# A change to a kernel

A Trainium2 kernel in Tile for eight cores. Each change is traced through the code before it is run; then its result is given, and at the end why.

## The inputs

From the reference program:

~~~python
D_MODEL = 1024
BATCH = 1
SEQ = 512
DEPTH = 2
N_MIXERS = 2
SSM_GROUP = 16
SSM_GROUPS = D_MODEL // SSM_GROUP
SSM_STATE = 64
CONV_WIDTH = 3
FFN_HIDDEN = ((8 * D_MODEL + 3 * 256 - 1) // (3 * 256)) * 256
N_SSM_LAYERS = (DEPTH + 1) // 2
N_CONV_LAYERS = DEPTH // 2
RMS_EPS = 1e-6
DT_MIN = 1e-3
DT_MAX = 1e-1
kernel_name = "hybrid_s5_shortconv_adaln"
~~~

The reference program's inputs, by name, type and shape, before any split over the cores:

~~~text
x: bfloat16 [1, 512, 1024]
c: bfloat16 [1, 1024]
norm1_g: bfloat16 [2, 1024]
norm2_g: bfloat16 [2, 1024]
w_ada: bfloat16 [2, 1024, 6144]
b_ada: bfloat16 [2, 6144]
ssm_a_re: bfloat16 [1, 64, 64]
ssm_a_im: bfloat16 [1, 64, 64]
ssm_log_step: bfloat16 [1, 64]
ssm_b_re: bfloat16 [1, 64, 64, 16]
ssm_b_im: bfloat16 [1, 64, 64, 16]
ssm_c_re: bfloat16 [1, 64, 16, 64]
ssm_c_im: bfloat16 [1, 64, 16, 64]
ssm_d: bfloat16 [1, 1024]
ssm_w_out: bfloat16 [1, 1024, 2048]
conv_w_in: bfloat16 [1, 1024, 3072]
conv_w: bfloat16 [1, 3, 1024]
conv_w_out: bfloat16 [1, 1024, 1024]
w_ffn_in: bfloat16 [2, 1024, 5632]
w_ffn_out: bfloat16 [2, 2816, 1024]
final_g: bfloat16 [1024]
~~~

## The kernel

This version passes the check below.

~~~python
from contextlib import ExitStack
import concourse.bass as bass
from concourse import mybir
F32 = mybir.dt.float32
BF16 = mybir.dt.bfloat16
AF = mybir.ActivationFunctionType
ALU = mybir.AluOpType
D = 1024
L = 512
H = 2
TH = L // H
FS = 352
FT = (128, 128, 96)
T = 8
NC = L // T
CH = NC // H
MAGIC = 12582912.0
TWO_PI = 6.283185307179586
C1 = 6.28125
C2 = 0.0019350051879882812
C3 = TWO_PI - C1 - C2
EPS = 1e-6
def input_shard_spec():
    c = ("core_a", "core_b", "hbm")
    return {
        "conv_w_out": (None, None, c),
        "w_ffn_out": (None, None, c),
        "ssm_a_re": (None, c, None),
        "ssm_a_im": (None, c, None),
        "ssm_log_step": (None, c),
        "ssm_b_re": (None, c, None, None),
        "ssm_b_im": (None, c, None, None),
        "ssm_c_re": (None, c, None, None),
        "ssm_c_im": (None, c, None, None),
        "ssm_d": (None, c),
        "conv_w": (None, None, c),
        "norm1_g": (None, c),
        "norm2_g": (None, c),
        "final_g": (c,),
    }
def kernel(tc, ins, outs):
    nc = tc.nc
    out = outs[0]
    v, s, g, te, sy = nc.vector, nc.scalar, nc.gpsimd, nc.tensor, nc.sync
    with (
        tc.sbuf_pool(name="const", bufs=1) as cp,
        tc.sbuf_pool(name="wts", bufs=1) as wp,
        tc.sbuf_pool(name="xch", bufs=1) as xp,
        tc.psum_pool(name="ps", bufs=8) as pp,
        ExitStack() as stack,
        tc.manual_schedule(),
    ):
        ep_cm = tc.sbuf_pool(name="early", bufs=1)
        ep = ep_cm.__enter__()
        def psum(shape, dt=F32, name="ps"):
            return pp.tile(shape, dt, name=name, tag="ps")
        ident_f = cp.tile([128, 128], F32, name="ident_f")
        ident = cp.tile([128, 128], BF16, name="ident")
        ones_f = cp.tile([128, 128], F32, name="ones_f")
        ones_b = cp.tile([128, 1], BF16, name="ones_b")
        mhalf = cp.tile([128, 4], F32, name="mhalf")
        mult = cp.tile([128, 74], F32, name="mult")
        BS = ep.tile([128, 2, 9, 4, 2, 16], BF16, name="BS")
        CC = ep.tile([128, 2, 9, 4, 2, 16], BF16, name="CC")
        KB = ep.tile([128, 8, 128], BF16, name="KB")
        U32 = mybir.dt.uint32
        v.memset(ones_f[:], 1.0)
        g.affine_select(out=ident_f[:], in_=ones_f[:], pattern=[[1, 128]], compare_op=ALU.is_equal,
                        fill=0.0, base=0, channel_multiplier=-1)
        g.iota(mult[:, 0:9], pattern=[[1, 9]], base=0, channel_multiplier=0, allow_small_or_imprecise_dtypes=True)
        g.iota(mult[:, 10:74], pattern=[[8, 64]], base=0, channel_multiplier=0, allow_small_or_imprecise_dtypes=True)
        v.memset(mult[:, 9:10], 0.5)
        v.memset(ones_b[:], 1.0)
        pair_f = cp.tile([2, 128], F32, name="pair_f")
        pair = cp.tile([2, 128], BF16, name="pair")
        g.affine_select(out=pair_f[:], in_=ones_f[0:2, :], pattern=[[1, 128]], compare_op=ALU.is_ge,
                        fill=0.0, base=0, channel_multiplier=-64)
        g.affine_select(out=pair[:], in_=pair_f[:], pattern=[[-1, 128]], compare_op=ALU.is_ge,
                        fill=0.0, base=63, channel_multiplier=64)
        magic_c = cp.tile([128, 2], F32, name="magic_c")
        v.memset(magic_c[:, 0:1], MAGIC)
        v.memset(magic_c[:, 1:2], -MAGIC)
        g.memset(CC[:].rearrange("p a b c d e -> p (a b c d e)").bitcast(U32), 0)
        v.memset(mhalf[:], -0.5)
        eps_c = cp.tile([128, 1], F32, name="eps_c")
        v.memset(eps_c[:], EPS)
        v.memset(BS[:].rearrange("p a b c d e -> p (a b c d e)").bitcast(U32), 0)
        v.tensor_copy(out=ident[:], in_=ident_f[:])
        ls24 = cp.tile([2, 4], BF16, name="ls24")
        s.dma_start(out=ls24[:], in_=ins["ssm_log_step"][0].rearrange("(q e) -> e q", e=2))
        warm = cp.tile([128, 1], F32, name="warm")
        s.activation(out=warm[:], in_=ones_f[:, 0:1], func=AF.Exp)
        rowsC = cp.tile([8, 128], BF16, name="rowsC")
        rowsA = cp.tile([14, 128], BF16, name="rowsA")
        rowsD = cp.tile([7, 128], BF16, name="rowsD")
        colS = cp.tile([128, 2, 4], BF16, name="colS")
        xo = wp.tile([128, 4, 128], BF16, name="xo")
        Bri = cp.tile([128, 2, 4, 16], BF16, name="Bri")
        Cin = ep.tile([128, 2, 64], BF16, name="Cin")
        xv = ins["x"][0].rearrange("(t p) d -> p t d", p=128)
        wada = wp.tile([128, 6, 8, 128], BF16, name="wada")
        wada1 = wp.tile([128, 8, 768], BF16, name="wada1")
        adav = ins["w_ada"].rearrange("l (k p) (m c) -> p l m k c", p=128, m=6)
        adav1 = ins["w_ada"][1].rearrange("(k p) n -> p k n", p=128)
        def load_ada(m, after=False):
            if after:
                g.memset(wada[:, m, 0, 0:1], 0.0)
            sy.dma_start(out=wada[:, m], in_=adav[:, 0, m, :, bass.ds(own, 128)])
        def load_ada1():
            for k in (0, 4):
                sy.dma_start(out=wada1[:, k : k + 4, :], in_=adav1[:, k : k + 4, bass.ds(pid * 768, 768)])
        sy.dma_start(out=colS[:, 1, :], in_=ins["ssm_a_im"][0].rearrange("(q e) p -> (e p) q", e=2))
        sy.dma_start(out=colS[:, 0, :], in_=ins["ssm_a_re"][0].rearrange("(q e) p -> (e p) q", e=2))
        s.dma_start(out=rowsC[:], in_=ins["c"].rearrange("o (k p) -> (o k) p", p=128))
        sy.dma_start(out=Bri[:, 0], in_=ins["ssm_b_re"][0].rearrange("(q e) p h -> (e p) q h", e=2))
        s.dma_start(out=Bri[:, 1], in_=ins["ssm_b_im"][0].rearrange("(q e) p h -> (e p) q h", e=2))
        wglu = wp.tile([128, 8, 2, 128], BF16, name="wglu")
        wfi = [wp.tile([128, 8, 2, FS], BF16, name="wfi0"), None]
        wfo = [wp.tile([128, 8, 3, 128], BF16, name="wfo0"), None]
        def load_fo(l, kt, after=False, eng=sy):
            r = FT[kt]
            if after:
                g.memset(wfo[l][0:r, 0, kt, 0:1], 0.0)
            ov = ins["w_ffn_out"][l].rearrange("(r f) c -> f r c", r=8)
            eng.dma_start(out=wfo[l][0:r, :, kt, :], in_=ov[kt * 128 : kt * 128 + r])
        load_fo(0, 0, eng=s)
        pid = sy.partition_id()
        own = pid * 128
        sy.dma_start(out=xo[:], in_=xv[:, :, bass.ds(own, 128)])
        load_ada(0)
        load_ada(1)
        for r, nm in enumerate(("ssm_c_re", "ssm_c_im")):
            g.dma_start(out=Cin[:, r, :], in_=ins[nm][0].rearrange("g h p -> (g h) p"))
        pid_g = g.partition_id()
        g.dma_start(
            out=rowsA[0:6, :],
            in_=ins["b_ada"][0].rearrange("(m c) -> m c", m=6)[:, bass.ds(pid_g * 128, 128)],
        )
        g.dma_start(out=rowsA[6:8, :], in_=ins["norm1_g"][:, :])
        g.dma_start(out=rowsA[8:14, :], in_=ins["b_ada"][1].rearrange("(b c) -> b c", c=128)[bass.ds(pid_g * 6, 6), :])
        g.dma_start(out=rowsD[0:2, :], in_=ins["norm2_g"][:, :])
        g.dma_start(out=rowsD[2:3, :], in_=ins["ssm_d"][:, :])
        g.dma_start(out=rowsD[3:6, :], in_=ins["conv_w"][0])
        g.dma_start(out=rowsD[6:7, :], in_=ins["final_g"].rearrange("(o c) -> o c", o=1))
        gv = ins["ssm_w_out"][0].rearrange("(k p) (m c) -> p k m c", p=128, m=2)
        wci = wp.tile([128, 8, 3, 128], BF16, name="wci")
        wco = wp.tile([128, 8, 128], BF16, name="wco")
        def load_fi(l, m, after=False, ks=(0, 4)):
            fv = ins["w_ffn_in"][l].rearrange("(k p) (m c) -> p k m c", p=128, m=2)
            for k in ks:
                if after:
                    g.memset(wfi[l][:, k, m, 0:1], 0.0)
                sy.dma_start(out=wfi[l][:, k : k + 4, m, :], in_=fv[:, k : k + 4, m, bass.ds(pid * FS, FS)])
        cvv = ins["conv_w_in"][0].rearrange("(k p) (m c) -> p k m c", p=128, m=3)
        def load_ci(m):
            g.memset(wci[:, 0, m, 0:1], 0.0)
            sy.dma_start(out=wci[:, :, m, :], in_=cvv[:, :, m, bass.ds(own, 128)])
        def load_co():
            g.memset(wco[:, 0, 0:1], 0.0)
            sy.dma_start(out=wco[:], in_=ins["conv_w_out"][0].rearrange("(k p) c -> p k c", p=128))
        src, dst, names = {}, {}, []
        def xbuf(n, ss, ds_, dt, share=None, ssrc=None):
            names.append(n)
            src[n] = ssrc if ssrc is not None else xp.tile(ss, dt, name=f"s_{n}")
            dst[n] = dst[share] if share else xp.tile(ds_, dt, name=f"d_{n}")
        xbuf("s0", [128, 4], [128, 8, 4], F32)
        xbuf("md0", [128, 1], [128, 8, 1], F32)
        xbuf("md1", [128, 6], [128, 8, 6], F32)
        for h in range(H):
            for n, sh in (("y", None), ("x1", None), ("x2", None), ("cv", "y"), ("x3", "x1")):
                xbuf(f"{n}{h}", [128, TH], [128, 8, TH], BF16, share=sh and f"{sh}{h}")
            for i in range(1, 4):
                xbuf(f"s{i}{h}", [128, 2], [128, 8, 2], F32)
            for l in range(2):
                for i in range(3):
                    xbuf(f"a{l}{i}{h}", [FT[i], TH], [FT[i], 8, TH], BF16, share=f"a0{i}{h}" if l else None)
            xbuf(f"sf{h}", [128, 2], [128, 8, 2], F32)
            xbuf(f"fin{h}", [128, 256], [128, 8, 256], BF16)
        uniq = list({id(t): t for t in dst.values()}.values())
        with tc.collective(replica_groups=[list(range(8))], sems=len(names),
                           shared_outs=[t[:] for t in uniq]) as cc:
            sem = dict(zip(names, cc.sems))
            def send(n):
                inc = cc.remote_dma_broadcast_einops(dst[n][:], src[n][:], remote_sem=sem[n], repeat="R p f -> S p R f")
                cc.wait_inc(sem[n], inc, acquire=[dst[n][:]])
            def t4(name, shape=(128, 4), dt=F32):
                return cp.tile(list(shape), dt, name=name)
            psB = psum([128, 4])
            te.matmul(psB[:], lhsT=pair[:], rhs=ls24[:], start=True, stop=True)
            dt = t4("dt")
            s.activation(out=dt[:], in_=psB[:], func=AF.Exp)
            lri = t4("lri", (128, 3, 4))
            v.tensor_scalar_mul(out=lri[:, 1], in0=colS[:, 1], scalar1=1.0 / TWO_PI)
            v.tensor_copy(out=lri[:, 2], in_=colS[:, 1])
            v.tensor_scalar_min(out=lri[:, 0], in0=colS[:, 0], scalar1=-1e-4)
            psC = psum([128, 8], BF16)
            te.transpose(psC[:], rowsC[:], ident[0:8, 0:8])
            tc8, hc8 = t4("tc8", (128, 8)), t4("hc8", (128, 8))
            cact = t4("cact", (128, 8), BF16)
            sqd, den, lrid = t4("sqd", (128, 3, 4)), t4("den"), t4("lrid", (128, 2, 4))
            xt = t4("xt", (128, 2, 4))
            v.tensor_tensor(out=sqd[:], in0=lri[:], in1=lri[:], op=ALU.mult)
            v.tensor_tensor(out=xt[:], in0=lri[:, 0:2], in1=dt[:].unsqueeze(1).to_broadcast([128, 2, 4]), op=ALU.mult)
            v.tensor_tensor(out=den[:], in0=sqd[:, 0], in1=sqd[:, 2], op=ALU.add)
            xx, th = xt[:, 0], xt[:, 1]
            kk, rn = t4("kk"), t4("rn")
            v.tensor_scalar_add(out=kk[:], in0=th, scalar1=MAGIC)
            v.reciprocal(out=den[:], in_=den[:])
            v.scalar_tensor_tensor(out=rn[:], in0=kk[:], scalar=-MAGIC, in1=th, op0=ALU.add, op1=ALU.subtract)
            earg = t4("earg", (128, 4, 9))
            v.tensor_tensor(out=earg[:], in0=mult[:, 0:9].unsqueeze(1).to_broadcast([128, 4, 9]),
                            in1=xx.unsqueeze(2).to_broadcast([128, 4, 9]), op=ALU.mult)
            tnh, mag = t4("tnh"), t4("mag", (128, 4, 9))
            s.activation(out=tnh[:], in_=xx, func=AF.Tanh, scale=0.5)
            s.activation(out=mag[:], in_=earg[:], func=AF.Exp)
            s.activation(out=tc8[:], in_=psC[:], func=AF.Tanh, scale=0.5)
            s.activation(out=hc8[:], in_=psC[:], func=AF.Copy, scale=0.5)
            ang = ep.tile([128, 2, 4, 10], F32, name="ang")
            rnd = ep.tile([128, 2, 4, 10], F32, name="rnd")
            ang2 = ep.tile([128, 4, 64], F32, name="ang2")
            rnd2 = ep.tile([128, 4, 64], F32, name="rnd2")
            WB, Bb = t4("WB", (128, 2, 4, 16)), t4("Bb", (128, 2, 4, 16))
            m1, m2 = t4("m1", (128, 2, 4, 16)), t4("m2", (128, 2, 4, 16))
            om, am0, ss = t4("om"), t4("am0"), t4("ss")
            def qb(a):
                return a.unsqueeze(1).unsqueeze(3).to_broadcast([128, 2, 4, 16])
            v.tensor_tensor(out=ang[:, 0], in0=mult[:, 0:10].unsqueeze(1).to_broadcast([128, 4, 10]),
                            in1=rn[:].unsqueeze(2).to_broadcast([128, 4, 10]), op=ALU.mult)
            v.tensor_tensor(out=lrid[:], in0=lri[:, 0:3:2], in1=den[:].unsqueeze(1).to_broadcast([128, 2, 4]), op=ALU.mult)
            v.tensor_scalar(out=om[:], in0=tnh[:], scalar1=-1.0, scalar2=1.0, op0=ALU.mult, op1=ALU.add)
            v.tensor_scalar_add(out=ang[:, 1], in0=ang[:, 0], scalar1=-0.25)
            v.tensor_tensor(out=m1[:], in0=Bri[:], in1=qb(lrid[:, 0]), op=ALU.mult)
            v.tensor_scalar_add(out=rnd[:], in0=ang[:], scalar1=MAGIC)
            v.reciprocal(out=om[:], in_=om[:])
            v.tensor_tensor(out=m2[:], in0=Bri[:], in1=qb(lrid[:, 1]), op=ALU.mult)
            v.scalar_tensor_tensor(out=ang[:], in0=rnd[:], scalar=-MAGIC, in1=ang[:], op0=ALU.add, op1=ALU.subtract)
            v.scalar_tensor_tensor(out=om[:], in0=tnh[:], scalar=2.0, in1=om[:], op0=ALU.mult, op1=ALU.mult)
            v.scalar_tensor_tensor(out=cact[:], in0=tc8[:], scalar=1.0, in1=hc8[:], op0=ALU.add, op1=ALU.mult)
            trig1 = t4("trig1", (128, 2, 4, 10))
            s.activation(out=trig1[:], in_=ang[:], func=AF.Sin, scale=6.283185)
            g.tensor_tensor(out=ang2[:], in0=mult[:, 10:74].unsqueeze(1).to_broadcast([128, 4, 64]),
                            in1=rn[:].unsqueeze(2).to_broadcast([128, 4, 64]), op=ALU.mult)
            Cin2 = ep.tile([128, 2, 2, 64], BF16, name="Cin2")
            g.tensor_copy(out=Cin2[:], in_=Cin[:].unsqueeze(2).to_broadcast([128, 2, 2, 64]))
            ssq = src["s0"]
            junk = ep.tile([128, 128], BF16, name="junk")
            for t in range(4):
                s.activation(out=junk[:], in_=xo[:, t], func=AF.Square, accum_out=ssq[:, t : t + 1])
            send("s0")
            load_ada(3, after=True)
            for m in (4, 2, 5):
                load_ada(m)
            for m in (1, 0):
                sy.dma_start(out=wglu[:, :, m, :], in_=gv[:, :, m, bass.ds(own, 128)])
            load_fi(0, 0)
            load_fi(0, 1)
            s.activation(out=rnd2[:], in_=ang2[:], func=AF.Identity, bias=magic_c[:, 0:1])
            s.activation(out=rnd2[:], in_=rnd2[:], func=AF.Identity, bias=magic_c[:, 1:2])
            g.tensor_tensor(out=ang2[:], in0=rnd2[:], in1=ang2[:], op=ALU.subtract)
            g.memset(KB[:].rearrange("p a b -> p (a b)").bitcast(U32), 0)
            v.tensor_tensor(out=WB[:, 0], in0=m1[:, 0], in1=m2[:, 1], op=ALU.add)
            v.tensor_tensor(out=WB[:, 1], in0=m1[:, 1], in1=m2[:, 0], op=ALU.subtract)
            A = t4("A", (128, 2, 4, 9))
            v.tensor_tensor(out=am0[:], in0=om[:], in1=trig1[:, 1, :, 1], op=ALU.mult)
            v.tensor_tensor(out=ss[:], in0=trig1[:, 0, :, 9], in1=trig1[:, 0, :, 9], op=ALU.mult)
            v.tensor_tensor(out=A[:], in0=trig1[:, :, :, 0:9],
                            in1=mag[:].unsqueeze(1).to_broadcast([128, 2, 4, 9]), op=ALU.mult)
            Aim, Are = A[:, 0], A[:, 1]
            v.scalar_tensor_tensor(out=am0[:], in0=ss[:], scalar=-2.0, in1=am0[:], op0=ALU.mult, op1=ALU.add)
            nAre = t4("nAre", (128, 4, 9))
            v.tensor_scalar_mul(out=nAre[:], in0=Are, scalar1=-1.0)
            v.tensor_tensor(out=m2[:], in0=WB[:], in1=qb(Aim[:, :, 1]), op=ALU.mult)
            v.tensor_tensor(out=m1[:], in0=WB[:], in1=qb(am0[:]), op=ALU.mult)
            v.tensor_tensor(out=Bb[:, 0], in0=m1[:, 0], in1=m2[:, 1], op=ALU.subtract)
            v.tensor_tensor(out=Bb[:, 1], in0=m1[:, 1], in1=m2[:, 0], op=ALU.add)
            rs0 = t4("rs0")
            p1, p2, p3, p4 = (ep.tile([128, 8, 4, 16], F32, name=f"p{i}") for i in range(1, 5))
            def bpow(a):
                return a[:, :, 0:8].rearrange("p q j -> p j q").unsqueeze(3).to_broadcast([128, 8, 4, 16])
            def bb(r):
                return Bb[:, r].unsqueeze(1).to_broadcast([128, 8, 4, 16])
            EH = [slice(0, 64), slice(64, 128)]
            v.tensor_tensor(out=p1[:], in0=bb(0), in1=bpow(Are), op=ALU.mult)
            v.tensor_tensor(out=p2[:], in0=bb(1), in1=bpow(Aim), op=ALU.mult)
            for e, ps_ in enumerate(EH):
                v.tensor_tensor(out=BS[ps_, 0, 0:8, :, e, :], in0=p1[ps_], in1=p2[ps_], op=ALU.subtract)
            v.tensor_tensor(out=p4[:], in0=bb(1), in1=bpow(Are), op=ALU.mult)
            v.tensor_tensor(out=p3[:], in0=bb(0), in1=bpow(Aim), op=ALU.mult)
            v.reduce_sum(out=rs0[:], in_=dst["s0"][:].rearrange("p r t -> p t r"), axis=mybir.AxisListType.X)
            v.tensor_scalar(out=rs0[:], in0=rs0[:], scalar1=1.0 / D, scalar2=EPS, op0=ALU.mult, op1=ALU.add)
            def heat0(n):
                ph = psum([128, 512], F32, name="ph")
                for _ in range(n):
                    te.matmul(ph[:], lhsT=ident[:], rhs=xo[:].rearrange("p a b -> p (a b)"), start=True, stop=True)
            psA = psum([128, 14], BF16)
            te.transpose(psA[:], rowsA[:], ident[0:14, 0:14])
            colA = t4("colA", (128, 21))
            s.copy(out=colA[:, 0:14], in_=psA[:])
            mods = t4("mods", (128, 12))
            def ada(m):
                pm = psum([128, 1])
                for k in range(8):
                    te.matmul(pm[:], lhsT=wada[:, m, k, :], rhs=cact[:, k : k + 1], start=(k == 0), stop=(k == 7))
                s.activation(out=mods[:, m : m + 1], in_=pm[:], func=AF.Identity, bias=colA[:, m : m + 1])
            def mod(l, m):
                return mods[:, l * 6 + m : l * 6 + m + 1]
            def aff(dst, l, m, gcol):
                gc = colA[:, gcol : gcol + 1]
                s.activation(out=dst, in_=mod(l, m), func=AF.Identity, scale=gc, bias=gc)
            ada(0)
            CT = t4("CT", (128, 2, 4, 16))
            pcs = []
            for r in (1, 0):
                pc = psum([128, 128], BF16)
                te.transpose(pc[:], Cin2[:, r].rearrange("p e c -> p (e c)"), ident[:])
                for e, ps_ in enumerate(EH):
                    pcs.append((r, e, ps_, pc[ps_].rearrange("p (q e h) -> p q e h", q=4, e=2)[:, :, e, :]))
            for r, e, ps_, a in pcs:
                s.copy(out=CT[ps_, r], in_=a)
            psD = psum([128, 7], BF16)
            te.transpose(psD[:], rowsD[:], ident[0:7, 0:7])
            ada(1)
            a0 = t4("a0", (128, 1))
            aff(a0[:], 0, 1, 6)
            s.copy(out=colA[:, 14:21], in_=psD[:])
            for r, e, ps_, a in pcs:
                s.activation(out=CC[ps_, r, 0, :, e, :], in_=a, func=AF.Copy, scale=-1.0 if r else 1.0)
            c1, c2, c3, c4 = (ep.tile([128, 8, 4, 16], F32, name=f"cc{i}") for i in range(4))
            def cpow(a):
                return a[:, :, 1:9].rearrange("p q j -> p j q").unsqueeze(3).to_broadcast([128, 8, 4, 16])
            def cb(r):
                return CT[:, r].unsqueeze(1).to_broadcast([128, 8, 4, 16])
            g.tensor_tensor(out=c3[:], in0=cb(1), in1=cpow(nAre[:]), op=ALU.mult)
            g.tensor_tensor(out=rs0[:], in0=rs0[:], in1=mhalf[:], op=ALU.pow)
            g.tensor_tensor(out=c4[:], in0=cb(0), in1=cpow(Aim), op=ALU.mult)
            for e, ps_ in enumerate(EH):
                g.tensor_tensor(out=CC[ps_, 1, 1:9, :, e, :], in0=c3[ps_], in1=c4[ps_], op=ALU.subtract)
            trig2 = ep.tile([128, 2, 4, 64], F32, name="trig2")
            sinh = ep.tile([128, 4, 64], F32, name="sinh")
            cosT, sinT = trig2[:, 1], trig2[:, 0]
            BT = ep.tile([128, 2, 8, 128], BF16, name="BT")
            def transposes(r):
                pts = []
                for j0 in range(0, 8, 4):
                    pt = psum([128, 4, 128], BF16)
                    for j in range(4):
                        te.transpose(pt[:, j, :], BS[:, r, j0 + j].rearrange("p a b c -> p (a b c)"), ident[:])
                    pts.append(pt)
                return pts
            heat0(3)
            for j, pt in enumerate(transposes(0)):
                s.copy(out=BT[:, 0, 4 * j : 4 * j + 4, :], in_=pt[:])
            heat0(3)
            for e, ps_ in enumerate(EH):
                v.tensor_tensor(out=BS[ps_, 1, 0:8, :, e, :], in0=p3[ps_], in1=p4[ps_], op=ALU.add)
            s.activation(out=sinT, in_=ang2[:], func=AF.Sin, scale=6.283185)
            s.activation(out=sinh[:], in_=ang2[:], func=AF.Sin, scale=3.1415925)
            s.activation(out=sinh[:], in_=sinh[:], func=AF.Square)
            s.activation(out=cosT, in_=sinh[:], func=AF.Copy, scale=-2.0, bias=1.0)
            pts = transposes(1)
            s.copy(out=BT[:, 1, 0:4, :], in_=pts[0][:])
            xs = t4("xs", (128, 4, 128), BF16)
            px = psum([128, 4, 128], BF16)
            for t in range(4):
                v.tensor_scalar_mul(out=xs[:, t], in0=xo[:, t], scalar1=rs0[:, t : t + 1])
                te.transpose(px[:, t, :], xs[:, t], ident[:])
            hT = ep.tile([128, T, NC], BF16, name="hT")
            s.activation(out=hT[:], in_=px[:].rearrange("p a b -> p (a b)").rearrange("p (c t) -> p t c", t=T),
                         func=AF.Identity, scale=a0[:], bias=mod(0, 0))
            v.tensor_tensor(out=c1[:], in0=cb(0), in1=cpow(Are), op=ALU.mult)
            v.tensor_copy(out=BT[:, 1, 4:8, :], in_=pts[1][:])
            v.tensor_tensor(out=c2[:], in0=cb(1), in1=cpow(Aim), op=ALU.mult)
            for e, ps_ in enumerate(EH):
                g.tensor_tensor(out=CC[ps_, 0, 1:9, :, e, :], in0=c1[ps_], in1=c2[ps_], op=ALU.subtract)
            T1 = ep.tile([128, 2, 4, NC], F32, name="T1", tag="p1")
            T2 = ep.tile([128, 2, 4, NC], F32, name="T2", tag="p2")
            Sq = [psum([128, 2, NC]) for _ in range(4)]
            for r in range(2):
                for q in range(4):
                    qs = slice(32 * q, 32 * q + 32)
                    for t in range(T):
                        te.matmul(Sq[q][:, r, :], lhsT=BT[qs, r, T - 1 - t, :], rhs=hT[qs, t, :],
                                  start=(t == 0), stop=(t == T - 1))
            rho = ep.tile([128, 2, 4, NC], F32, name="rho")
            s.copy(out=rho[:], in_=mag[:, :, 8].unsqueeze(1).unsqueeze(3).to_broadcast([128, 2, 4, NC]))
            dgd = t4("dgd", (128, 128), BF16)
            s.activation(out=dgd[:], in_=ident_f[:], func=AF.Copy, scale=colA[:, 16:17])
            for q in range(4):
                v.tensor_tensor(out=T1[:, :, q], in0=Sq[q][:], in1=cosT[:, q].unsqueeze(1).to_broadcast([128, 2, NC]), op=ALU.mult)
                v.tensor_tensor(out=T2[:, :, q], in0=Sq[q][:], in1=sinT[:, q].unsqueeze(1).to_broadcast([128, 2, NC]), op=ALU.mult)
            pk = psum([128, 8, 32], F32)
            for j in range(8):
                for q in range(4):
                    qs = slice(32 * q, 32 * q + 32)
                    for r in range(2):
                        te.matmul(pk[qs, j, :], lhsT=BS[:, r, j, q].rearrange("p a b -> p (a b)"),
                                  rhs=CC[:, r, 0, q].rearrange("p a b -> p (a b)"), start=(r == 0),
                                  stop=(r == 1 and j > 0), skip_group_check=True)
                    if j == 0:
                        te.matmul(pk[qs, 0, :], lhsT=dgd[:, qs], rhs=ident[:, qs], start=False, stop=True, skip_group_check=True)
            for q in range(4):
                qs = slice(32 * q, 32 * q + 32)
                s.copy(out=KB[qs, :, qs], in_=pk[qs])
            v.memset(rho[:, :, :, 0:1], 0.0)
            W = ep.tile([128, 2, 4, NC], F32, name="W", tag="p3")
            v.tensor_tensor(out=W[:, 0], in0=T1[:, 0], in1=T2[:, 1], op=ALU.add)
            v.tensor_tensor(out=W[:, 1], in0=T1[:, 1], in1=T2[:, 0], op=ALU.subtract)
            V = ep.tile([128, 2, 4, NC], F32, name="V", tag="p4")
            v.tensor_tensor_scan(out=V[:].rearrange("p a b c -> p (a b c)"), data0=rho[:].rearrange("p a b c -> p (a b c)"),
                                 data1=W[:].rearrange("p a b c -> p (a b c)"), initial=0.0, op0=ALU.mult, op1=ALU.add)
            for m in (3, 4, 2, 5):
                ada(m)
            s.copy(out=src["md0"][:], in_=mod(0, 3))
            send("md0")
            xr = [cp.tile([128, L], F32, name=f"xr{i}") for i in range(4)]
            px2 = psum([128, 4, 128], BF16)
            for t in range(4):
                te.transpose(px2[:, t, :], xo[:, t], ident[:])
            s.copy(out=xr[0][:], in_=px2[:].rearrange("p a b -> p (a b)"))
            Y = [psum([128, T, CH], F32, name="Y") for _ in range(H)]
            for h in range(H):
                for j in range(T):
                    te.matmul(Y[h][:, j:T, :], lhsT=KB[:, j, :], rhs=hT[:, 0 : T - j, h * CH : (h + 1) * CH],
                              start=(j == 0), stop=False, skip_group_check=True)
            s.activation(out=warm[:], in_=ones_f[:, 0:1], func=AF.Gelu_apprx_tanh)
            X = ep.tile([128, 2, 4, NC + 1], BF16, name="X")
            v.memset(X[:, :, :, 0:1], 0.0)
            U1 = [ep.tile([128, 2, 4, CH], F32, name=f"U1{h}") for h in range(H)]
            U2 = [ep.tile([128, 2, 4, CH], F32, name=f"U2{h}") for h in range(H)]
            for h in range(H):
                cs = slice(h * CH, (h + 1) * CH)
                cbt = cosT[:, :, cs].unsqueeze(1).to_broadcast([128, 2, 4, CH])
                sbt = sinT[:, :, cs].unsqueeze(1).to_broadcast([128, 2, 4, CH])
                v.tensor_tensor(out=U1[h][:], in0=V[:, :, :, cs], in1=cbt, op=ALU.mult)
                (g if h else v).tensor_tensor(out=U2[h][:], in0=V[:, :, :, cs], in1=sbt, op=ALU.mult)
                if h == 0:
                    xs_ = slice(1, 1 + CH)
                    v.tensor_tensor(out=X[:, 0, :, xs_], in0=U1[h][:, 0], in1=U2[h][:, 1], op=ALU.subtract)
                    v.tensor_tensor(out=X[:, 1, :, xs_], in0=U1[h][:, 1], in1=U2[h][:, 0], op=ALU.add)
            xs_ = slice(1 + CH, 1 + 2 * CH)
            v.tensor_tensor(out=X[:, 0, :, xs_], in0=U1[1][:, 0], in1=U2[1][:, 1], op=ALU.subtract)
            v.tensor_tensor(out=X[:, 1, :, xs_], in0=U1[1][:, 1], in1=U2[1][:, 0], op=ALU.add)
            for h in range(H):
                cs = slice(h * CH, (h + 1) * CH)
                for q in range(4):
                    qs = slice(32 * q, 32 * q + 32)
                    for t in range(T):
                        for r in range(2):
                            te.matmul(Y[h][qs, t, :], lhsT=CC[:, r, t + 1, q].rearrange("p a b -> p (a b)"),
                                      rhs=X[:, r, q, cs], start=False, stop=True, skip_group_check=True)
                s.activation(out=src[f"y{h}"][:].rearrange("p (c t) -> p t c", t=T), in_=Y[h][:],
                             func=AF.Gelu_apprx_tanh)
                send(f"y{h}")
            load_fo(0, 1, after=True)
            ep_cm.__exit__(None, None, None)
            kp = stack.enter_context(tc.sbuf_pool(name="work", bufs=2, reuse_waits="tile"))
            wl = stack.enter_context(tc.sbuf_pool(name="late", bufs=1, reuse_waits="tile"))
            wfi[1] = wl.tile([128, 8, 2, FS], BF16, name="wfi1")
            wfo[1] = wl.tile([128, 8, 3, 128], BF16, name="wfo1")
            norms = ((0, 4, 3, 14), (1, 1, 0, 7), (1, 4, 3, 15))
            g1h = cp.tile([128, 1], F32, name="g1h")
            gates = (g1h[:], mod(0, 5), mod(1, 2))
            av = cp.tile([128, 3], F32, name="av")
            gav = cp.tile([128, 3], F32, name="gav")
            shb = cp.tile([128, 3, 8], BF16, name="shb")
            xa_ = [cp.tile([128, L], F32, name=f"xa{i}") for i in range(2)]
            def norm_gain(i):
                l, ms, mb, gc = norms[i]
                aff(av[:, i : i + 1], l, ms, gc)
                s.activation(out=gav[:, i : i + 1], in_=av[:, i : i + 1], func=AF.Copy, scale=gates[i])
            def prescale(i):
                s.activation(out=xa_[i % 2][:], in_=xr[i][:], func=AF.Copy, scale=av[:, i : i + 1])
            s.activation(out=g1h[:], in_=mod(0, 2), func=AF.Copy, scale=0.5)
            norm_gain(0)
            prescale(0)
            s.activation(out=warm[:], in_=ones_f[:, 0:1], func=AF.Silu)
            v.tensor_copy(out=shb[:, 0], in_=dst["md0"][:, :, 0])
            def bias_of(w, ni, cols, b):
                pb = psum([128, len(cols)])
                v.memset(pb[:], 0.0)
                for i, (m, c0, cn) in enumerate(cols):
                    for k in range(8):
                        te.matmul(pb[0:cn, i : i + 1], lhsT=w[:, k, m, c0 : c0 + cn], rhs=shb[:, ni, k : k + 1],
                                  start=(k == 0), stop=(k == 7), skip_group_check=True)
                v.tensor_copy(out=b[:], in_=pb[:])
            fcols = [(m, 128 * i, FT[i]) for i in range(3) for m in range(2)]
            bf = [None, None]
            def heat(n):
                ph = psum([128, 512], F32, name="ph")
                for _ in range(n):
                    te.matmul(ph[:], lhsT=ident[:], rhs=wglu[:, 0:2].rearrange("p a b c -> p (a b c)"), start=True, stop=True)
            def rms_cols(sname):
                rs = kp.tile([128, 2], F32, name="rs")
                v.reduce_sum(out=rs[:], in_=dst[sname][:].rearrange("p r t -> p t r"), axis=mybir.AxisListType.X)
                v.tensor_scalar(out=rs[:], in0=rs[:], scalar1=1.0 / D, scalar2=EPS, op0=ALU.mult, op1=ALU.add)
                g.tensor_tensor(out=rs[:], in0=rs[:], in1=mhalf[:, 0:2], op=ALU.pow)
                return rs
            def rms_diag(rs):
                dg = kp.tile([128, 2, 128], F32, name="dg")
                v.tensor_tensor(out=dg[:], in0=ident_f[:].unsqueeze(1).to_broadcast([128, 2, 128]),
                                in1=rs[:].unsqueeze(2).to_broadcast([128, 2, 128]), op=ALU.mult)
                return dg
            def rms_rows(dg):
                pr = psum([128, TH])
                te.matmul(pr[:], lhsT=ones_f[:], rhs=dg[:].rearrange("p a b -> p (a b)"), start=True, stop=True)
                rb = kp.tile([128, TH], F32, name="rb")
                s.copy(out=rb[:], in_=pr[:])
                return rb
            def mm8(w, xa, c0, cn, m):
                p = psum([128, TH])
                for k in range(8):
                    te.matmul(p[0:cn], lhsT=w[:, k, m, c0 : c0 + cn], rhs=xa[:, k, :], start=(k == 0), stop=(k == 7))
                return p
            def ffn_in(l, h, xname, dg, b, hooks=(), rpos=1):
                xa = dst[xname]
                rb = None
                hooks = dict(hooks)
                def hook(k):
                    if k in hooks:
                        hooks[k]()
                ps = []
                def finish(i):
                    n = FT[i]
                    pg, pu = ps[2 * i], ps[2 * i + 1]
                    an = f"a{l}{i}{h}"
                    tg = kp.tile([128, TH], F32, name="tg")
                    v.tensor_tensor(out=tg[0:n], in0=pg[0:n], in1=rb[0:n], op=ALU.mult)
                    sg = kp.tile([128, TH], F32, name="sg")
                    s.activation(out=sg[0:n], in_=tg[0:n], func=AF.Silu, bias=b[0:n, 2 * i : 2 * i + 1])
                    tu = kp.tile([128, TH], F32, name="tu")
                    v.tensor_tensor(out=tu[0:n], in0=pu[0:n], in1=rb[0:n], op=ALU.mult)
                    hook(20 + i)
                    v.scalar_tensor_tensor(out=src[an][:], in0=tu[0:n], scalar=b[0:n, 2 * i + 1 : 2 * i + 2],
                                           in1=sg[0:n], op0=ALU.add, op1=ALU.mult)
                    send(an)
                    hook(10 + i)
                done = 0
                for j in range(6):
                    ps.append(mm8(wfi[l], xa, 128 * (j // 2), FT[j // 2], j % 2))
                    hook(j)
                    if j == rpos:
                        rb = rms_rows(dg() if callable(dg) else dg)
                    while rb is not None and 2 * done + 1 <= j:
                        finish(done)
                        done += 1
            def residual(i, pz, h):
                hs = slice(h * TH, (h + 1) * TH)
                xn, sn = f"x{i + 1}{h}", f"s{i + 1}{h}"
                xb = xa_[i % 2]
                v.scalar_tensor_tensor(out=src[xn][:], in0=pz, scalar=gav[:, i : i + 1], in1=xb[:, hs], op0=ALU.mult, op1=ALU.add)
                send(xn)
                v.scalar_tensor_tensor(out=xr[i + 1][:, hs], in0=pz, scalar=gates[i], in1=xr[i][:, hs], op0=ALU.mult, op1=ALU.add)
                sq = kp.tile([128, TH], BF16, name="sq")
                s.activation(out=sq[:], in_=xr[i + 1][:, hs], func=AF.Square)
                def stat():
                    pst = psum([128, 2])
                    for t in range(2):
                        te.matmul(pst[:, t : t + 1], lhsT=sq[:, t * 128 : t * 128 + 128], rhs=ones_b[:], start=True, stop=True)
                    s.copy(out=src[sn][:], in_=pst[:])
                    send(sn)
                return stat
            stats = []
            pgv = []
            bf[0] = cp.tile([128, 6], F32, name="bf0")
            bias_of(wfi[0], 0, fcols, bf[0])
            heat(2)
            for h in range(H):
                ya = dst[f"y{h}"]
                pg = mm8(wglu, ya, 0, 128, 1)
                pv = mm8(wglu, ya, 0, 128, 0)
                tg = kp.tile([128, TH], F32, name="tg")
                s.activation(out=tg[:], in_=pg[:], func=AF.Tanh, scale=0.5)
                mix = kp.tile([128, TH], F32, name="mix")
                v.scalar_tensor_tensor(out=mix[:], in0=tg[:], scalar=1.0, in1=pv[:], op0=ALU.add, op1=ALU.mult)
                if h == 1:
                    stats[0]()
                stats.append(residual(0, mix[:], h))
            heat(7)
            stats[1]()
            box = {}
            load_fo(0, 2, after=True)
            load_ada1()
            pid_s = s.partition_id()
            def ada1():
                pm = psum([128, 6])
                v.memset(pm[:], 0.0)
                for i in range(6):
                    for k in range(8):
                        te.matmul(pm[:, i : i + 1], lhsT=wada1[:, k, 128 * i : 128 * i + 128], rhs=cact[:, k : k + 1],
                                  start=(k == 0), stop=(k == 7), skip_group_check=True)
                v.tensor_tensor(out=src["md1"][:], in0=pm[:], in1=colA[:, 8:14], op=ALU.add)
                send("md1")
            def mods1():
                blk = dst["md1"][:].rearrange("p r i -> p (r i)").rearrange("p (m j) -> p m j", j=8)
                s.copy(out=mods[:, 6:12].unsqueeze(2), in_=blk[:, :, bass.ds(pid_s, 1)])
                for i in range(2):
                    s.copy(out=shb[:, 1 + i], in_=blk[:, 3 * i, :])
            def pre0():
                box["dg0"] = rms_diag(rms_cols("s10"))
            def next_cols(sname):
                def f():
                    box["rs1"] = rms_cols(sname)
                return f
            def next_diag():
                box["dg1"] = rms_diag(box["rs1"])
            ffn_in(0, 0, "x10", lambda: box["dg0"], bf[0],
                   [(0, pre0), (10, next_cols("s11")), (11, next_diag), (12, lambda: (load_ci(1), load_ci(2)))])
            ffn_in(0, 1, "x11", lambda: box["dg1"], bf[0],
                   [(3, ada1), (12, lambda: load_ci(0))])
            mods1()
            norm_gain(1)
            prescale(1)
            stats = []
            for h in range(H):
                po = psum([128, TH])
                for i in range(3):
                    for r in range(8):
                        te.matmul(po[:], lhsT=wfo[0][0 : FT[i], r, i, :], rhs=dst[f"a0{i}{h}"][:, r, :],
                                  start=(i == 0 and r == 0), stop=(i == 2 and r == 7))
                    if h == 1 and i == 0:
                        stats[0]()
                stats.append(residual(1, po[:], h))
                if h == 0:
                    load_co()
            bc = cp.tile([128, 3], F32, name="bc")
            dgw = cp.tile([128, 3, 128], BF16, name="dgw")
            for j in range(3):
                v.tensor_scalar_mul(out=dgw[:, j], in0=ident_f[:], scalar1=colA[:, 17 + j : 18 + j])
            cvb = cp.tile([128, L + 2], BF16, name="cvb")
            v.memset(cvb[:, 0:2], 0.0)
            def conv_gate(h, pcg, pvv, rb):
                tcg = kp.tile([128, TH], F32, name="tg")
                v.tensor_tensor(out=tcg[:], in0=pcg[:], in1=rb[:], op=ALU.mult)
                scg = kp.tile([128, TH], F32, name="sg")
                s.activation(out=scg[:], in_=tcg[:], func=AF.Identity, bias=bc[:, 1:2])
                tv = kp.tile([128, TH], F32, name="tu")
                v.tensor_tensor(out=tv[:], in0=pvv[:], in1=rb[:], op=ALU.mult)
                v.scalar_tensor_tensor(out=cvb[:, 2 + h * TH : 2 + (h + 1) * TH], in0=tv[:], scalar=bc[:, 2:3],
                                       in1=scg[:], op0=ALU.add, op1=ALU.mult)
            def conv_out(h, pbg, rb):
                pcv = psum([128, TH])
                for j in range(3):
                    te.matmul(pcv[:], lhsT=dgw[:, j], rhs=cvb[:, h * TH + j : h * TH + j + TH], start=(j == 0), stop=(j == 2))
                tb = kp.tile([128, TH], F32, name="mix")
                v.tensor_tensor(out=tb[:], in0=pbg[:], in1=rb[:], op=ALU.mult)
                v.scalar_tensor_tensor(out=src[f"cv{h}"][:], in0=tb[:], scalar=bc[:, 0:1], in1=pcv[:],
                                       op0=ALU.add, op1=ALU.mult)
                send(f"cv{h}")
            xa, xb_ = dst["x20"], dst["x21"]
            heat(4)
            pcg = mm8(wci, xa, 0, 128, 1)
            rsA = rms_cols("s20")
            stats[1]()
            load_fi(1, 0, after=True)
            norm_gain(2)
            prescale(2)
            pvv = mm8(wci, xa, 0, 128, 2)
            bias_of(wci, 1, [(m, 0, 128) for m in range(3)], bc)
            dgA = rms_diag(rsA)
            pbg = mm8(wci, xa, 0, 128, 0)
            rb = rms_rows(dgA)
            conv_gate(0, pcg, pvv, rb)
            rsB = rms_cols("s21")
            pcg1 = mm8(wci, xb_, 0, 128, 1)
            conv_out(0, pbg, rb)
            dgB = rms_diag(rsB)
            pvv1 = mm8(wci, xb_, 0, 128, 2)
            rb1 = rms_rows(dgB)
            pbg1 = mm8(wci, xb_, 0, 128, 0)
            conv_gate(1, pcg1, pvv1, rb1)
            conv_out(1, pbg1, rb1)
            load_fi(1, 1, after=True)
            grow = cp.tile([128, 2, 128], F32, name="grow")
            def last_rows():
                dgg = kp.tile([128, 2, 128], F32, name="dg")
                for j, col in enumerate((mod(1, 5), colA[:, 20:21])):
                    v.tensor_scalar_mul(out=dgg[:, j], in0=ident_f[:], scalar1=col)
                pgr = psum([128, 256])
                te.matmul(pgr[:], lhsT=ones_f[:], rhs=dgg[:].rearrange("p a b -> p (a b)"), start=True, stop=True)
                s.copy(out=grow[:].rearrange("p a b -> p (a b)"), in_=pgr[:])
            def fold_out(i):
                n = FT[i]
                v.tensor_tensor(out=wfo[1][0:n, :, i, :], in0=wfo[1][0:n, :, i, :],
                                in1=grow[0:n, 0].unsqueeze(1).to_broadcast([n, 8, 128]), op=ALU.mult)
            stats = []
            bf[1] = cp.tile([128, 6], F32, name="bf1")
            for h in range(H):
                ca = dst[f"cv{h}"]
                po = psum([128, TH])
                for k in range(8):
                    te.matmul(po[:], lhsT=wco[:, k], rhs=ca[:, k, :], start=(k == 0), stop=(k == 7))
                stats.append(residual(2, po[:], h))
                if h == 0:
                    bias_of(wfi[1], 2, fcols, bf[1])
                    heat(2)
            stats[0]()
            heat(2)
            def pre0():
                box["rs0"] = rms_cols("s30")
                stats[1]()
                load_fo(1, 0, after=True)
                load_fo(1, 1)
                load_fo(1, 2)
            def pre1():
                box["dg0"] = rms_diag(box["rs0"])
            ffn_in(1, 0, "x30", lambda: box["dg0"], bf[1],
                   [(1, pre0), (2, pre1), (10, next_cols("s31")), (11, next_diag), (12, last_rows)], 2)
            ffn_in(1, 1, "x31", lambda: box["dg1"], bf[1], [(20, lambda: fold_out(0)), (10, lambda: fold_out(1)), (11, lambda: fold_out(2))])
            root = cp.tile([128, 2], F32, name="root")
            s.activation(out=root[:, 0:1], in_=ones_f[:, 0:1], func=AF.Sqrt)
            for h in range(H):
                po = [psum([128, 128]) for _ in range(2)]
                for t in range(2):
                    ts = slice(h * TH + t * 128, h * TH + t * 128 + 128)
                    te.matmul(po[t][:], lhsT=xr[3][:, ts], rhs=ident_f[:], start=True, stop=False, skip_group_check=True)
                for i in range(3):
                    for t in range(2):
                        for r in range(8):
                            te.matmul(po[t][:], lhsT=dst[f"a1{i}{h}"][:, r, t * 128 : t * 128 + 128],
                                      rhs=wfo[1][0 : FT[i], r, i, :], start=False, stop=(i == 2 and r == 7),
                                      skip_group_check=True)
                fs, zs = src[f"sf{h}"], src[f"fin{h}"]
                q4 = kp.tile([128, 128], BF16, name="q4")
                for t in range(2):
                    s.activation(out=q4[:], in_=po[t][:], func=AF.Square, accum_out=fs[:, t : t + 1])
                    v.tensor_tensor(out=zs[:, 128 * t : 128 * t + 128], in0=po[t][:], in1=grow[:, 1], op=ALU.mult)
                send(f"sf{h}")
                send(f"fin{h}")
            for h in range(H):
                fd = dst[f"fin{h}"]
                tot = kp.tile([128, 2], F32, name="tot")
                v.reduce_sum(out=tot[:], in_=dst[f"sf{h}"][:].rearrange("p r t -> p t r"),
                             axis=mybir.AxisListType.X)
                s.activation(out=tot[:], in_=tot[:], func=AF.Sqrt, scale=1.0 / D, bias=eps_c[:])
                v.reciprocal(out=tot[:], in_=tot[:])
                for t in range(2):
                    ot = kp.tile([128, 8, 128], BF16, name=f"ot{h}{t}", bufs=1)
                    zin = fd[:, :, t * 128 : t * 128 + 128]
                    r0 = h * TH + t * 128
                    v.tensor_scalar_mul(out=ot[:], in0=zin, scalar1=tot[:, t : t + 1])
                    (sy if t == 0 else s).dma_start(out=out[0, r0 : r0 + 128, :], in_=ot[:].rearrange("p a b -> p (a b)"))
~~~

## The check

Each version is built for the chip and then run in the instruction-level simulator with its race detector on. The run must end, and the outputs must be finite and agree with the reference within bounds. A version can fail by a data race, a semaphore race, a deadlock, NaN or inf, wrong values, a read of memory that it has not written, or a refusal by the build. The simulator fills memory that was never written with NaN and refuses most reads of bytes that still belong to an earlier tile. Tile gives a tile its slot at its first write; tiles of one tag take their slots in the order in which the code first writes them, while other ready work may be reordered; a deadlock over slots is found when the kernel is built.

## Change 1, to the kernel above

~~~diff
--- before.py
+++ after.py
@@ -483,6 +483,22 @@
                         te.matmul(pb[0:cn, i : i + 1], lhsT=w[:, k, m, c0 : c0 + cn], rhs=shb[:, ni, k : k + 1],
                                   start=(k == 0), stop=(k == 7), skip_group_check=True)
                 v.tensor_copy(out=b[:], in_=pb[:])
+            def bias_rows(w, ni, l):
+                rows = cp.tile([1, 2, FS], F32, name=f"brow{l}")
+                for m in range(2):
+                    pr = psum([1, FS])
+                    for k in range(8):
+                        te.matmul(pr[:], lhsT=shb[:, ni, k : k + 1], rhs=w[:, k, m, :], start=(k == 0), stop=(k == 7))
+                    s.copy(out=rows[:, m], in_=pr[:])
+                bf[l] = cp.tile([128, 6], F32, name=f"bf{l}")
+                def cols():
+                    pb = psum([128, 6])
+                    v.memset(pb[:], 0.0)
+                    for i, (m, c0, cn) in enumerate(fcols):
+                        te.matmul(pb[0:cn, i : i + 1], lhsT=rows[:, m, c0 : c0 + cn], rhs=ones_f[0:1, 0:1],
+                                  start=True, stop=True, skip_group_check=True)
+                    v.tensor_copy(out=bf[l][:], in_=pb[:])
+                return cols
             fcols = [(m, 128 * i, FT[i]) for i in range(3) for m in range(2)]
             bf = [None, None]
             def heat(n):
@@ -561,9 +577,7 @@
                 return stat
             stats = []
             pgv = []
-            bf[0] = cp.tile([128, 6], F32, name="bf0")
-            bias_of(wfi[0], 0, fcols, bf[0])
-            heat(2)
+            heat(4)
             for h in range(H):
                 ya = dst[f"y{h}"]
                 pg = mm8(wglu, ya, 0, 128, 1)
@@ -575,7 +589,7 @@
                 if h == 1:
                     stats[0]()
                 stats.append(residual(0, mix[:], h))
-            heat(7)
+            bcols = bias_rows(wfi[0], 0, 0)
             stats[1]()
             box = {}
             load_fo(0, 2, after=True)
@@ -604,7 +618,7 @@
             def next_diag():
                 box["dg1"] = rms_diag(box["rs1"])
             ffn_in(0, 0, "x10", lambda: box["dg0"], bf[0],
-                   [(0, pre0), (10, next_cols("s11")), (11, next_diag), (12, lambda: (load_ci(1), load_ci(2)))])
+                   [(0, pre0), (1, bcols), (10, next_cols("s11")), (11, next_diag), (12, lambda: (load_ci(1), load_ci(2)))])
             ffn_in(0, 1, "x11", lambda: box["dg1"], bf[0],
                    [(3, ada1), (12, lambda: load_ci(0))])
             mods1()
@@ -652,6 +666,7 @@
             rsA = rms_cols("s20")
             stats[1]()
             load_fi(1, 0, after=True)
+            load_fi(1, 1)
             norm_gain(2)
             prescale(2)
             pvv = mm8(wci, xa, 0, 128, 2)
@@ -669,7 +684,6 @@
             pbg1 = mm8(wci, xb_, 0, 128, 0)
             conv_gate(1, pcg1, pvv1, rb1)
             conv_out(1, pbg1, rb1)
-            load_fi(1, 1, after=True)
             grow = cp.tile([128, 2, 128], F32, name="grow")
             def last_rows():
                 dgg = kp.tile([128, 2, 128], F32, name="dg")
@@ -683,7 +697,8 @@
                 v.tensor_tensor(out=wfo[1][0:n, :, i, :], in0=wfo[1][0:n, :, i, :],
                                 in1=grow[0:n, 0].unsqueeze(1).to_broadcast([n, 8, 128]), op=ALU.mult)
             stats = []
-            bf[1] = cp.tile([128, 6], F32, name="bf1")
+            last_rows()
+            heat(2)
             for h in range(H):
                 ca = dst[f"cv{h}"]
                 po = psum([128, TH])
@@ -691,8 +706,7 @@
                     te.matmul(po[:], lhsT=wco[:, k], rhs=ca[:, k, :], start=(k == 0), stop=(k == 7))
                 stats.append(residual(2, po[:], h))
                 if h == 0:
-                    bias_of(wfi[1], 2, fcols, bf[1])
-                    heat(2)
+                    bcols = bias_rows(wfi[1], 2, 1)
             stats[0]()
             heat(2)
             def pre0():
@@ -704,7 +718,7 @@
             def pre1():
                 box["dg0"] = rms_diag(box["rs0"])
             ffn_in(1, 0, "x30", lambda: box["dg0"], bf[1],
-                   [(1, pre0), (2, pre1), (10, next_cols("s31")), (11, next_diag), (12, last_rows)], 2)
+                   [(1, pre0), (2, lambda: (pre1(), bcols())), (10, next_cols("s31")), (11, next_diag)], 2)
             ffn_in(1, 1, "x31", lambda: box["dg1"], bf[1], [(20, lambda: fold_out(0)), (10, lambda: fold_out(1)), (11, lambda: fold_out(2))])
             root = cp.tile([128, 2], F32, name="root")
             s.activation(out=root[:, 0:1], in_=ones_f[:, 0:1], func=AF.Sqrt)
~~~

### Trace

1. The hunks, in order.
 - New helper `bias_rows`: per layer a `cp` tile `brow{l}` [1, 2, 352] F32, two PSUM tiles [1, 352], tile `bf{l}`, and a closure `cols` with one PSUM tile [128, 6].
 - `bias_of(wfi[0], ...)` and its `bf0` go; `heat(2)` becomes `heat(4)`.
 - `heat(7)` becomes `bcols = bias_rows(wfi[0], 0, 0)`.
 - The first `ffn_in` gains hook `(1, bcols)`.
 - `load_fi(1, 1)` moves up behind `load_fi(1, 0, after=True)` and loses its two memsets.
 - `last_rows()` moves from hook 12 to ahead of the wco loop, with `heat(2)`; the `bf1` tile moves into `bias_rows`.
 - `bias_rows(wfi[1], 2, 1)` replaces `bias_of` at h == 0.
 - Hook 2 of layer 1 becomes `pre1(), bcols()`.

2. Row matmuls. `lhsT=shb[:, ni, k : k + 1]` is [128, 1] and `rhs=w[:, k, m, :]` is [128, 352], both BF16, so the output is [1, 352] F32. That is 1408 bytes, inside one 2 KiB bank. k = 0 starts the group, k = 1..6 add and k = 7 stops. Each m has its own tile, so no second group opens in that bank. `s.copy(out=rows[:, m], in_=pr[:])` is [1, 352] on both sides, from PSUM on ScalarE, which may read it.

3. Column matmuls. `fcols` runs (0,0,128), (1,0,128), (0,128,128), (1,128,128), (0,256,96), (1,256,96). The last ends at 352 = FS, in bounds. `lhsT=rows[:, m, c0 : c0 + cn]` is [1, cn] and `rhs=ones_f[0:1, 0:1]` is [1, 1]; both are F32 at partition 0, so K = 1 matches and out[p] = row[c0 + p]. Column i then holds what `bias_of` put there: gate at 2i, up at 2i + 1. F32 matmuls already occur in `rms_rows`.

4. Can `start=True` on column 1 destroy column 0? The Trainium skill's PSUM page says a first matmul clears the bits of the bank over the quadrants written, not the data. Every group here is a single matmul, so nothing is later added to column 0. Partitions 96..127 of columns 4 and 5 receive no matmul; `v.memset(pb[:], 0.0)` fills them before `v.tensor_copy(out=bf[l][:], in_=pb[:])`. No byte of that copy is unwritten.

5. Is bf written before it is read? `bias_rows` sets `bf[l]` when called, so the argument `bf[0]` is a tile and not None. In layer 0, at j = 1, `hook(j)` runs `bcols` first, then `rms_rows`, then `finish(0)`, whose Silu reads `b[0:n, 0:1]`. In layer 1, `rpos` = 2 keeps `rb` None at j = 0 and 1; at j = 2 the hook runs `bcols` before `finish(0)`. Both write first in code order, and Tile makes the cross-engine wait. The name `bcols` is rebound between the layers: layer 0 passed the first closure as an object, and layer 1's lambda looks up the second. `fcols` and `bf` are defined below the helper but before its first call.

6. Slots of tag "ps", eight of them. From `heat(4)` the order is ph 0, pg 1, pv 2, pg 3, pv 4, pst 5, row tiles 6 and 7, pst 8, ps0 9, ps1 10, pb 11, pr 12. pb needs tile 3's slot, freed by the Tanh of h = 1; pr needs tile 4's, freed by the mix. Later ps2 is 13 (needs 5), ps3 14 (6), ps4 15 (7) and ps5 16 (8), all freed by earlier copies. For layer 1 the order is ps0, ps1, pst, ps2, pb, pr, ps3, ps4, ps5; `finish(0)` at j = 2, ahead of ps5, frees ps0's slot. No slot waits on code placed behind it.

7. Can the queues cross? VectorE at hook 0 does the s10 reduction and the `dg` multiply, then at hook 1 the memset and the copy of pb. TensorE does ps0, ps1, six small matmuls, then `rms_rows`. The copy waits for matmuls that need only the memset and `rows`; `rms_rows` needs `dg`, issued before the memset. ScalarE's `rows` copies sit ahead of `stats[1]()` and need only the row matmuls, which need `shb` and wfi0. Send x11 is issued before `bias_rows`, and s11 before `ffn_in`. No cycle, across cores either.

8. The dropped memsets of `load_fi(1, 1)`. wfi1 lies on bytes of the closed early pool, so does its m = 1 half start too soon? `load_fi(1, 0, after=True)` comes first: `g.memset(wfi[l][:, k, m, 0:1], 0.0)` is the tile's first write, so the slot is taken there. The m = 0 DMAs on `sy` then overwrite those memset bytes, so `sy` must wait for them. The new DMAs follow on the same `sy` queue, and a DMA's wait is held on the issuing sequencer, so they issue after it. They need no completion order against the m = 0 DMAs: the halves are disjoint, and both k values cover all of m = 1. The first readers, the `rhs=w[:, k, m, :]` matmuls, come much later and are tracked. Whether the manual schedule or `reuse_waits="tile"` adds more is not printed.

9. Moved `last_rows`. `mod(1, 5)` is mods column 11, filled by `mods1()`; `colA[:, 20:21]` comes from psD. Tag "dg" has two slots: dgA, dgB, dgg, dg0, dg1. dgg takes dgA's slot, read last by the first conv `rms_rows`; dg0 takes dgB's. `grow` is made just above and read later by `fold_out` and the final product.

10. Space, each tile rounded to 32 bytes. cp about 24,736, wp 55,296, xp 70,848 and early 46,752 make 197,632. Two `brow` tiles of 2816 add 5632, giving 203,264 against about 212,992 usable: 9.7 KB spare. Late plus work is 17,408 + 22,144 = 39,552, below early.

11. Weighing. Biases keep their values and layout, rows staying F32, and removing heat matmuls takes no data away. The riskiest new access is the unguarded m = 1 DMA into recycled bytes; the preceding `load_fi(1, 0, after=True)`, whose memsets hold `sy` first, closes it. No fault was found, so the forecast is that the version passes.

Verdict before the run: it passes the check (chance of passing: 86 in 100).

### Result

The version passed the check.

## Why change 1 passed

A near version read memory that it had not written, or went out of bounds:

~~~text
concourse.bass_interp.WorkerFailure: Worker process crashed during simulation: 2 (exit code 1), 3 (exit code 1), 4 (exit code 1), 5 (exit code 1), 6 (exit code 1), 7 (exit code 1), 8 (exit code 1)
Worker 2 raised RuntimeError: Attempt to read data for sbuf tensor bf1_1496 (id: 221) accessed memory that's uninitialized
(The other workers' errors are in this exception's `raised`, and on stderr.)
~~~

From that version to this one:

~~~diff
--- before.py
+++ after.py
@@ -719,5 +719,5 @@
                 box["dg0"] = rms_diag(box["rs0"])
             ffn_in(1, 0, "x30", lambda: box["dg0"], bf[1],
-                   [(1, pre0), (2, pre1), (3, bcols), (10, next_cols("s31")), (11, next_diag)], 2)
+                   [(1, pre0), (2, lambda: (pre1(), bcols())), (10, next_cols("s31")), (11, next_diag)], 2)
             ffn_in(1, 1, "x31", lambda: box["dg1"], bf[1], [(20, lambda: fold_out(0)), (10, lambda: fold_out(1)), (11, lambda: fold_out(2))])
             root = cp.tile([128, 2], F32, name="root")
~~~

The point that separates the two versions is the first read of `bf[1]` in layer 1. That `ffn_in` call is made with `rpos` 2. At j = 2 it runs `hook(j)`, then `rb = rms_rows(...)`, then the `while` loop. That loop calls `finish(0)`, since 2·0 + 1 ≤ 2. The Silu there reads `b[0:n, 0:1]`, and the `v.scalar_tensor_tensor` that writes `src[an]` reads column 1.

`bias_rows` itself creates the `bf1` tile but does not write it. The write is `v.tensor_copy(out=bf[l][:], in_=pb[:])` inside the closure that `bcols` names. This version runs it from `(2, lambda: (pre1(), bcols()))`, so the write precedes the read in code order and Tile orders the engines.

The near version had `(2, pre1), (3, bcols)`. There `finish(0)` ran at j = 2, one trip before the copy, and its message names `bf1_1496` as uninitialized. The rule comes from the code and that message: a tile that an activation or a VectorE instruction reads, as `bf1` is here, must be written, in code order, before its first read, and the dependency that Tile itself adds for a read does not reach forward to a later write.

In the kernel before the change, `bias_of(wfi[1], 2, fcols, bf[1])` filled the tile in the `wco` loop before `ffn_in`. Layer 0 has `rpos` 1 and `(1, bcols)`, so it keeps the same order.

The trace in hindsight. The forecast was right. Step 5 decided it: it ran j = 0, 1 and 2 with `rpos` 2 and placed `bcols` ahead of `finish(0)`, the order the near version broke. The sizes and slot orders were recounted (1408 bytes per row tile, 203,264 bytes in all, 39,552 for late plus work). Step 8 left open what `reuse_waits="tile"` and the manual schedule add; the pass settles for the simulator that the unguarded `load_fi(1, 1)` was accepted. A chip run was not run.

To carry over. When a tile's write is moved into a hook of a loop, run the loop by hand with that call's own parameters and check that the hook's trip comes at or before the first consumer's, and ahead of it within the same trip.
